# A change to a kernel

A Trainium2 kernel in raw Bass. Each change is traced through the code before it is run; then its result is given, and at the end why.

## The inputs

From the reference program:

~~~python
D_MODEL = 1024
BATCH = 1
SEQ = 256
DEPTH = 1
GRID_W = 64
CTX_LEN = 256
HGRN_HEADS = 4
HGRN_DK = 128
HGRN_DV = 128
HGRN_WIDTH = HGRN_HEADS * HGRN_DK
HGRN_CHUNK = 64
SGU_GROUPS = 4
SGU_CHUNK = 128
SGU_WIDTH = 512
SGU_GROUP_DIM = SGU_WIDTH // SGU_GROUPS
ROWS_PER_SGU_CHUNK = SGU_CHUNK // GRID_W
N_EXPERTS = 16
EXPERT_FF = 2048
CAPACITY_FACTOR = 2
N_MOD = 6
EPS = 1e-6
IN_COLS = 5 * HGRN_WIDTH + 2 * SGU_WIDTH + 2 * D_MODEL
GLA_HEADS = 4
GLA_DK = 128
GLA_DV = 256
GLA_KW = GLA_HEADS * GLA_DK
GLA_VW = GLA_HEADS * GLA_DV
GATE_RANK = 16
GATE_NORMALIZER = 16.0
GLA_CHUNK = 64
CONV_WIDTH = 1024
CONV_GROUPS = 8
CONV_K = 3
PLE_DIM = 256
SPLITS = [GLA_KW, GLA_KW, GLA_VW, GLA_VW, GATE_RANK,
          CONV_WIDTH, CONV_WIDTH, CONV_WIDTH, CONV_WIDTH,
          D_MODEL, D_MODEL]
IN_COLS_2 = sum(SPLITS)
_drawn_inputs = setup_inputs
def setup_inputs(seed=0):
    out = dict(first_inputs(seed))
    for name, value in second_inputs(seed + 1).items():
        if name != "x":
            out[name + "_2"] = value
    return out
def setup_inputs(seed=0):
    import zlib
    import numpy as np
    out = dict(_drawn_inputs(seed))
    spreads = {}
    factors = {'ctx': 7.957,
     'c_ctx': 7.812,
     'norm_ffn_w': 3.087,
     'hgrn_lb_logits': 6.969,
     'hgrn_norm_w': 5.081,
     'sgu_norm_w': 5.005,
     'sgu_b': 5.274,
     'b_merge_2': 8.0,
     'b_gk_2': 8.0,
     'gla_norm_g_2': 4.485,
     'norm_ple_g_2': 22.341}
    for name, (base, spread) in spreads.items():
        noise = np.random.default_rng([zlib.crc32(name.encode()), seed]).standard_normal(out[name].shape)
        drawn = base * np.exp(spread * noise) if base else spread * noise
        out[name] = __import__('jax').numpy.asarray(drawn.astype(out[name].dtype))
    for name, factor in factors.items():
        out[name] = (out[name] * factor).astype(out[name].dtype)
    return out
~~~

## The kernel

This version passes the check below. Parts that the changes do not touch are left out, as marked.

~~~python
from contextlib import ExitStack
import numpy as np
import concourse.bass as bass
from concourse import mybir
F32 = mybir.dt.float32
U8 = mybir.dt.uint8
FR = mybir.dt.float32r
ALU = mybir.AluOpType
ACT = mybir.ActivationFunctionType
AX = mybir.AxisListType.X
T = 256
D = 1024
NE = 16
EPS = 1e-6
SLOT = 2048
BASE, MORE, AUX = 5, 14, 6
# ... lines 17 to 33 left out
    def at(self, *event):
        return self.sem, self.value[event] if self.counted else self.step
# ... lines 36 to 40 left out
    wait_ge = then_inc = dma_start = activation = transpose = matmul
    tensor_tensor = tensor_scalar = scalar_tensor_tensor = tensor_tensor_scan = tensor_copy = matmul
    copy_predicated = tensor_reduce = reciprocal = memset = max = match_replace = preload_act_table_set = matmul
def program(nc, a, out):
    ctx = ExitStack()
    with ctx:
        names = []
        def signal(name, step=1):
            names.append(Signal(ctx.enter_context(nc.semaphore(name)), step))
            return names[-1]
        TOT = 52992
        ctx.enter_context(nc.sbuf_tensor("arena", [128, TOT], F32))
        arena = nc.sbuf_base - 4 * TOT
        pos = [0]
        def put(name, n, at=None, dtype=F32):
            o = pos[0] if at is None else at
            if at is None:
                pos[0] = o + (n + 7) // 8 * 8
            assert o + n <= TOT, (name, o, n)
            return nc.alloc_sbuf_tensor_at(name, [128, n], dtype, offset=arena + 4 * o)[:, :]
        def both(name, n, at=None):
            o = pos[0] if at is None else at
            return put(name, n, at), put(name + "_r", n, o, FR)
        v8 = lambda x: x.rearrange("p (k t) -> p k t", k=8)
        v4 = lambda x: x.rearrange("p (h t) -> p h t", h=4)
        v2 = lambda x: x.rearrange("p (i n) -> p i n", i=2)
        flat = lambda x: x.rearrange("p h t -> p (h t)")
        pair = lambda x, hh: flat(x[:, 2 * hh:2 * hh + 2, :])
        B = [ctx.enter_context(nc.psum_tensor(f"B{i}", [128, 512], F32))[:, :] for i in range(8)]
        slots_at = pos[0]
# ... lines 71 to 80 stand in the diff
        csil = put("csil", 256).rearrange("p (k r) -> p k r", k=8)
        mod = put("mod", 96).rearrange("p (m r) -> p m r", r=2)
        swm = put("swm", 16).rearrange("p (k r) -> p k r", r=2)
        swf = put("swf", 8)
        lbv_at = pos[0]
        lbv = put("lbv", 32)
        ctmp = put("ctmp", 64)
        wr = put("wr", 128).rearrange("p (k n) -> p k n", k=8)
        pos[0] += 32
        affk_at = pos[0]
        pos[0] += 64
        zone = pos[0]
        page = lambda i: zone + i * SLOT
        slots += [put(f"xslot{i}", SLOT, page(i)) for i in range(MORE)]
        HTh_at = zone
        HTh = v8(put("hh", 4096, dtype=FR))
        pt_at = pos[0]
        PT0 = put("PT", 2048)
        PT = PT0.rearrange("p (j h i) -> p j h i", j=2, h=4)
        kb_at = pos[0]
        kb, qT = v4(put("kb", 1024)), v4(put("qT", 1024))
        e_at = pos[0]
        EK, EQ = v4(put("EK", 1024)), v4(put("EQ", 1024))
        vx = v2(put("vx", 1024))
        St = put("St", 1024).rearrange("p (d n) -> p d n", d=2)
        HT0, HTl0 = both("h", 4096)
        HT, HTl = v8(HT0), v8(HTl0)
        WH = [put(f"whi{i}", 2048, dtype=FR) for i in range(3)]
        XC_at = pos[0]
        XC = v8(put("ctx", 2048))
        vc0 = put("vc", 1024)
        vc, gT = v2(vc0), v4(vc0)
        wtok_at = pos[0]
        wtok0, MGl0 = both("wtok", 2048)
        wtok, SB = v2(wtok0), v8(wtok0)
        bf_at = pos[0]
        bf0, oTh0 = both("bf", 1024)
        bb0, uTh0 = both("bb", 1024)
        kf0, oTl0 = both("kf", 1024)
        bf, bb, kf, oT = v4(bf0), v4(bb0), v4(kf0), v4(kf0)
        m_at = pos[0]
        MK, MQ = v4(put("MK", 1024)), v4(put("MQ", 1024))
        MGh = v8(put("mgh", 2048, XC_at, FR))
        u_at = pos[0]
        uT0, uTl0 = both("uT", 1024)
        uT = v4(uT0)
        oTh, oTl, uTh, uTl = v4(oTh0), v4(oTl0), v4(uTh0), v4(uTl0)
        svt = v2(put("svt", 1024))
        tmp = [put(f"tmp{i}", 512) for i in range(6)]
        wst = v4(put("wst", 512))
        bsb = v4(put("bsb", 512))
        assert pos[0] <= TOT
        wctx = SA = XC
        rmix = tmp[3]
        gate_buf = (tmp[0], tmp[3], wctx[:, 6:8, :].rearrange("p i t -> p (i t)"))
        MG, MGl = SB, v8(MGl0)
        for i, at in enumerate((XC_at, wtok_at, u_at, pt_at, HTh_at, HTh_at + SLOT)):
# ... lines 138 to 148 stand in the diff
        XS = [v8(put(f"xs{i}", 2048, page(14 + i))) for i in range(2)]
        sqn = v8(put("sqn", 2048, page(14)))
        pos[0] = page(16)
        Pm = put("pick", 1024).rearrange("p (i e s) -> p i e s", i=2, e=16)
        PR = put("pr", 256).rearrange("p (i r s) -> p i r s", i=2, r=4)
        Gt = put("gt", 256)
        sgm = put("sgm", 512)
        YE = put("ye", 1024)
        hid, hidT = put("hid", 512), put("hidT", 512)
        assert pos[0] <= page(18)
        pp0 = put("pp", 2048, page(18))
        affk = put("affk", 32, affk_at).rearrange("p (i n) -> p i n", i=2)
        gkw0, gkl_ = both("gkw", 128, lbv_at)
        gkh_ = put("gkh", 128, lbv_at + 128, FR)
        WH2 = [put(f"whj{i}", 2048, page(p), FR) for i, p in enumerate((14, 15, 0))]
        YH, YL = v8(put("yh", 2048, page(7), FR)), v8(put("yl", 2048, page(8), FR))
        SQ3 = put("sq3", 2048, page(9))
        vk0 = put("vk", 2048, page(10))
        vk = v2(vk0)
        sqa, sqb = v8(SQ3), v8(vk0)
        pos[0] = page(11)
        rs3, rt3, rr, gkl, wgk, rrc = (put(n_, m) for n_, m in (
            ("rs3", 256), ("rt3", 256), ("rr", 256), ("gkl", 256), ("wgk", 512), ("rrc", 8)))
        HNh = v8(put("hnh", 2048, page(12), FR))
        hn, hnl = both("hn", 2048, page(13))
        c2, c2l = both("c2", 2048, page(6))
        PT2, mg2l = both("PT2", 2048, page(1))
        UU0 = put("UU", 2048, page(2))
        UU, MGh2 = v8(UU0), v8(put("mgh2", 2048, page(2), FR))
        qq = put("qk", 2048, page(3))
        q2, k2 = v4(qq[:, 0:1024]), v4(qq[:, 1024:2048])
        K2_, Q2_ = v4(put("E2k", 1024, page(4))), v4(put("E2q", 1024, page(4) + 1024))
        o2h = v8(put("o2h", 2048, page(4), FR))
        MK2, MQ2 = v4(put("M2k", 1024, page(5))), v4(put("M2q", 1024, page(5) + 1024))
        GC = v8(put("GC", 2048, page(5)))
        GA = v8(put("GA", 2048, page(9)))
        C2h = v8(put("c2h", 2048, page(7), FR))
        o2_, o2l = both("o2", 2048, page(8))
        pos[0] = page(16)
# ... lines 188 to 196 left out
        one = ones[:, 0:1]
        onr = one.broadcast_to([128, 256])
# ... lines 199 to 222 left out
            (wide_tiles if key == "v2" else tiles)(key, a["w_in2"], c0, count)
        for c in range(4):
            tiles(("a2", c), a["wa2"], 256 * c, 1)
            tiles(("c2", c), a["wc2"], 256 * c, 1)
        tiles("wo2", a["wo2"], 0, 4)
        tiles("wpg", a["wpg"], 0, 4)
        NT = len(TILES)
        def tile_slot(n):
            return (n - SECOND) % BASE if n >= SECOND else n % BASE if n else BASE - 1
        def raw(n):
            return slots[tile_slot(n)][:, 0:TILES[n][1] * TILES[n][2]]
        def lo_(n):
            return slots_r[tile_slot(n)][:, 0:TILES[n][1] * TILES[n][2]]
        def hi_(n):
            return (WH[n % 3] if n < SECOND else WH2[(n - SECOND) % 3])[:, 0:TILES[n][1] * TILES[n][2]]
        kn8 = lambda x: x.rearrange("p (k n) -> p k n", k=8)
        kn_ = lambda x, n: x.rearrange("p (k n) -> p k n", k=TILES[n][1])
        LATER = [(q, k) for q in (1, 2) for k in range(8)]
        PIECES = {li: (2 * li, 2 * li + 1) for li in range(2, 8)}
        def ada_slot(q, k):
            if q == 0:
                return k if k < 4 else BASE + MORE + (2, 4, 5, 3)[k - 4]
            j = LATER.index((q, k))
            return BASE + MORE + (1 if j % 2 else 2 if j < 4 else 0)
        ada_row = lambda q: tmp[3 + q] if q else tmp[2]
        ada_src = lambda q, k: a["ada_w"][k * 128:(k + 1) * 128, q * 2048:(q + 1) * 2048]
        ada_two = lambda k, kn: a["ada_w"][k * 128:(k + kn) * 128, 0:2048].rearrange("(k p) (s c) -> p k s c", k=kn, s=2)
        ada_tail = [put(f"atail{i}", SLOT, at) for i, at in enumerate((kb_at, bf_at))]
        tail_at = lambda i: ada_tail[i // 2][:, i % 2 * 1024:i % 2 * 1024 + 1024].rearrange("p (k n) -> p k n", k=2)
        zone_at = lambda i: BASE + i
# ... lines 253 to 259 stand in the diff
        load_of = {t: load for load in LOADS for t in range(load[0], load[0] + load[1])}
        tile_page = lambda t: load_of[t][2]
        homes = {(n, r): put({1: "one", 2: "pair", 4: "four"}[n] + str(r), n * SLOT, page(17) if r == EXTRA else slots_at + r * SLOT if r < BASE else page(r - BASE))
                 for _, n, r in LOADS}
        def tile_at_page(t):
            t0, n, r = load_of[t]
            return homes[n, r][:, (t - t0) * SLOT:(t - t0 + 1) * SLOT]
        in_slot = lambda s, load: load[2] <= s < load[2] + load[1]
        def last_tile(s):
            return max(load[0] + load[1] - 1 for load in LOADS if in_slot(s, load))
        def before(load):
            t0, n, r = load
            earlier = [x[0] + s - x[2] for x in LOADS if x[0] < t0 for s in range(r, r + n) if in_slot(s, x)]
            return max(earlier) if earlier else None
        def expert_src(t, n):
            e_, m, k = t // 24, t % 24 // 8, t % 8
            if t < 24 and m == 2:
                return a["wd"][e_, 256 * k:256 * k + 512, :].rearrange("(p c) n -> p (c n)", c=4)
            if m == 2:
                rows = a["wd"][e_, 1024 * (k // 4):1024 * (k // 4) + 1024, :].rearrange("(p c) n -> p (c n)", c=8)
            else:
                rows = a["wu" if m else "wg"][e_, 512 * (k // 4):512 * (k // 4) + 512, :].rearrange("(p c) n -> p (c n)", c=4)
            return rows[:, k % 4 * SLOT:(k % 4 + n) * SLOT]
        wpp = put("wpp", SLOT, page(16)).rearrange("p (k n) -> p k n", k=2)
        pp_bank = (6, 2, 3, 5)
        first_bank = lambda k: (7, 1)[k % 2]
        pT = [put("pT0", 256, csil_at), put("pT1", 256, page(19))]
        units = [("q", i) for i in range(2)] + [("f", d, h) for d in range(2) for h in range(4)]
        units += [("v", i) for i in range(4)] + [("sv", h, i) for h in range(2) for i in range(2)]
        units += [(n_, i) for n_, m in (("u", 2), ("g", 2), ("A", 4), ("C", 4)) for i in range(m)]
        units += [(n_, c, i) for c in range(2) for n_ in "ab" for i in range(2)]
        units += [(n_, i) for n_, m in (("wo", 4), ("q2", 2), ("k2", 2)) for i in range(m)]
        units += [("v2", g, i) for g in range(2) for i in range(2)]
        units += [(n_, i) for n_ in ("cc", "xo", "cb", "zc", "zo", "ga", "gc") for i in range(4)]
        units += [(n_, c) for c in range(4) for n_ in ("a2", "c2")]
        units += [(n_, i) for n_ in ("wo2", "wpg") for i in range(4)]
# ... lines 296 to 312 left out
        p_ada, p_proj, p_sum, p_score, p_misc, p_exp, p_scat = (signal(n) for n in (
# ... lines 314 to 316 left out
        v_step, v_left, v_clamp, v_h, v_lvl, v_kq, v_keep, v_mid, v_x, v_moe, v_lo = (signal(n) for n in (
# ... lines 318 to 320 left out
        def sync(e):
# ... lines 322 to 334 left out
            for k in range(2, 8):
                ada_head(k)
                if k == 3:
                    e.dma_start(ident, a["ident"]).then_inc(*l_id())
# ... lines 339 to 361 left out
            e.dma_start(flat(bsb), a["sgu_b"].rearrange("(o g) t -> o (g t)", o=1).broadcast_to([128, 512])).then_inc(*l_bsb())
# ... lines 363 to 376 left out
                    ada(*LATER[j])
            for n in range(10, SECOND):
                li = n - BASE - NO["V", 0]
                if li == 1:
                    later(2)
                    later(3)
                e.wait_ge(*p_proj.at("tile", n - BASE))
                weights(n)
                if li == 1:
                    e.wait_ge(*p_misc.at("wtok", 1, 1))
                    ada(*LATER[4])
                    e.wait_ge(*p_misc.at("state", 1))
                    ada(*LATER[5])
                for j in PIECES.get(li, ()):
                    later(j + 2)
                if n == NO["A", 0] + BASE:
                    e.wait_ge(*p_misc.at("o", 3))
                    experts(0)
                    experts(2)
                if n == NO["A", 3] + BASE:
                    e.wait_ge(*v_mid.at("uT"))
                    experts(12)
                if n == NO["C", 2] + BASE:
                    experts(15)
                if n == NO["C", 3] + BASE:
                    experts(4)
                    experts(6)
            for t in [8, 9, 10, 16, 11, 17, 18, 20, 14] + [load[0] for load in LOADS if load[0] > 20]:
                load = load_of[t]
                if t == 8:
                    e.wait_ge(*p_proj.at("b", 1, 1))
# ... lines 408 to 413 stand in the diff
                elif t == 18:
# ... lines 415 to 420 stand in the diff
            for n in range(SECOND, NT):
                if n < SECOND + BASE:
                    e.wait_ge(*p_exp.at("tile", last_tile(tile_slot(n))))
                else:
                    e.wait_ge(*p_proj.at("tile", n - BASE))
                weights(n)
                if n == SECOND + BASE - 1:
                    e.wait_ge(*p_exp.at("tile", last_tile(zone_at(11))))
                    e.dma_start(wgk[0:16, :], a["w_gk2"]).then_inc(*l_gk())
            for c in range(4):
                e.wait_ge(*v_x.at("final", c))
                e.dma_start(out.rearrange("(k p) t -> p k t", p=128)[:, 2 * c:2 * c + 2, :], MG2[:, 2 * c:2 * c + 2, :]).then_inc(*stored())
            e.wait_ge(*stored.now())
        def scalar(e):
            e.dma_start(vec, a["vec"]).then_inc(*l_vec())
            e.preload_act_table_set("natural_log_exp_and_others")
            def hi(n):
                e.wait_ge(*tile_at(n))
                if SECOND <= n < SECOND + 3:
                    e.wait_ge(*p_exp.at("tile", 24 * NE - 9))
                elif n >= 3:
                    e.wait_ge(*p_proj.at("tile", n - 3))
                e.activation(hi_(n), raw(n), ACT.Copy).then_inc(*a_hi(n))
            def rstd(dst, src, n, *key):
                e.activation(dst, src, ACT.Ln, bias=vc_("eps"), scale=1.0 / n).then_inc(*a_left(*key))
                e.wait_ge(*a_left.now())
                e.activation(dst, dst, ACT.Exp, scale=-0.5).then_inc(*a_norm(*key))
            def sigmoid(x, *key):
                e.wait_ge(*v_clamp.at(*key))
                e.activation(x, x, ACT.Exp, scale=-1.0).then_inc(*a_step())
                e.wait_ge(*a_step.now())
# ... lines 452 to 528 left out
            def states():
                for d in range(2):
                    for i in range(2):
                        e.wait_ge(*p_misc.at("wtok", d, i))
                        e.activation(wtok[:, i, 512 * d:512 * d + 512], B[4 + i], ACT.Copy).then_inc(*a_left("wtok", d, i))
                for d in range(2):
                    e.wait_ge(*p_misc.at("state", d))
# ... lines 536 to 547 left out
            def work(li):
# ... lines 549 to 555 left out
                elif li < 4:
# ... lines 557 to 562 left out
                elif li < 6:
# ... lines 564 to 567 left out
                elif li < 8:
# ... lines 569 to 619 left out
            rstd(rsc[:, 0:2], B[4][:, 0:2], D, "ffn")
            e.wait_ge(*v_moe.at("logits"))
            e.activation(affk, affk, ACT.Exp).then_inc(*a_step("aff"))
            for c in (1, 0):
                for i in range(2):
                    e.wait_ge(*p_misc.at("xt", c))
                    e.activation(H2k[:, i, 512 * c:512 * c + 512].rearrange("p (k q) -> p k q", k=4), B[2 * c + i].rearrange("p (q k) -> p k q", k=4),
                                 ACT.Copy, scale=rsc[:, i:i + 1]).then_inc(*a_left("h2k", c, i))
            def gather_first(k):
                e.wait_ge(*p_misc.at("gather first", k))
                e.activation(XF[:, k, :], B[first_bank(k)][:, 0:32], ACT.Identity, bias=ffp[:, 8 + k:9 + k], scale=ffp[:, k:k + 1]).then_inc(*a_moe("xs first", k))
            def gather(half, k):
                b, c0 = gather_bank(half, k), 0 if half else 32
                e.wait_ge(*p_misc.at("gather", half, k))
                e.activation(XS[half][:, k, c0:256], B[b][:, 0:256 - c0], ACT.Identity, bias=ffp[:, 8 + k:9 + k], scale=ffp[:, k:k + 1]).then_inc(*a_moe("xs", half, k))
            def pp_left(c):
                e.wait_ge(*p_misc.at("pp", c))
# ... lines 637 to 639 left out
            for x in range(NE):
# ... lines 641 to 645 left out
                if x == 0:
                    e.wait_ge(*p_exp.at("tile", last_tile(EXTRA)))
# ... lines 648 to 652 left out
                e.wait_ge(*p_exp.at("hidT", x))
# ... lines 654 to 660 left out
                e.wait_ge(*p_exp.at("tile", 24 * x + 23))
# ... lines 662 to 667 left out
            e.wait_ge(*p_exp.at("tile", 24 * NE - 9))
# ... lines 669 to 795 left out
        def vector(e):
# ... lines 797 to 838 left out
            def ada_rows(q):
                o = mod[:, 16 * q:16 * q + 16, :].rearrange("p (j c) r -> p j c r", j=4)
                i0 = B[1].rearrange("p (c j r) -> p j c r", c=4, j=4)
                bias = vc_("ada_b", 16 * q, 16).rearrange("p (j c o) -> p j c o", j=4, o=1).broadcast_to([128, 4, 4, 2])
# ... lines 843 to 845 left out
            nb = vc_("nmix", 0, 8).rearrange("p (k o) -> p k o", o=1).broadcast_to([128, 8, 2])
# ... lines 847 to 925 left out
            for u, (d, h) in enumerate(gate_of):
# ... lines 927 to 943 left out
                if u == 0:
                    e.wait_ge(*g_misc.at("ones"))
# ... lines 946 to 950 left out
            def elements(li, rest=None):
# ... lines 952 to 969 left out
                rf = F_[:, :, 0, s - 1:s].broadcast_to([128, n, s])
                rb = B_[:, :, 1, 0:1].broadcast_to([128, n, s])
                e.tensor_tensor(K_[:, :, 0, :], rf, F_[:, :, 0, :], ALU.subtract).then_inc(*v_step())
                e.tensor_tensor(K_[:, :, 1, :], rb, B_[:, :, 1, :], ALU.subtract).then_inc(*v_lvl(li))
                if li == 0:
# ... lines 975 to 977 left out
                    e.tensor_tensor(Q1[:, :, 1, :], F1[:, :, 1, :], F1[:, :, 0, s1 - 1:s1].broadcast_to([128, n1, s1]), ALU.subtract).then_inc(*v_step())
                    e.tensor_tensor(Q1[:, :, 0, :], B1[:, :, 0, :], B1[:, :, 1, 0:1].broadcast_to([128, n1, s1]), ALU.subtract).then_inc(*v_lvl("q", 1))
# ... lines 980 to 986 left out
            def scores(li):
                s = LEVELS[li]
                for j in range(2):
# ... lines 990 to 999 left out
                    else:
                        m = msk[:, li - 1, :].rearrange("p (o i) -> p o i", o=1).broadcast_to([128, 4, 128])
# ... lines 1002 to 1027 left out
            def work(li):
                if li < 2:
                    pass
                elif li < 4:
                    for i in range(2):
                        gelu(svt[:, i, 256 * (li - 2):256 * (li - 2) + 256], B_of["sv", li - 2, i][:, 0:256], 256, 2 - 2 * i, "sv", li - 2, i)
                elif li < 6:
                    gelu(pair(uT, li - 4), B_of["u", li - 4], 512, 2 - 2 * (li - 4), "u", li - 4)
                elif li < 8:
# ... lines 1037 to 1058 left out
            for i in range(2):
# ... lines 1060 to 1065 left out
                e.tensor_tensor(v4(sv), v4(sv), ss.rearrange("p (g o) -> p g o", o=1).broadcast_to([128, 4, 128]), ALU.mult).then_inc(*v_mid("sv", i))
            gates("A", 1)
            for h in (1, 3):
                e.wait_ge(*p_misc.at("o", h))
# ... lines 1070 to 1080 left out
            for g in range(4):
                pv = B[4 + g // 2][:, 256 * (g % 2):256 * (g % 2) + 256].rearrange("p (i t) -> p i t", i=2)
                bs = bsb[:, g:g + 1, :].broadcast_to([128, 2, 128])
                m = tmp[3][:, 256 * (g % 2):256 * (g % 2) + 256].rearrange("p (i t) -> p i t", i=2)
                e.wait_ge(*p_misc.at("sgu", g // 2))
# ... lines 1086 to 1098 left out
            e.scalar_tensor_tensor(ffs[:, 0:8], mod[:, 32:40, 0], 1.0, vc_("nffn", 0, 8), ALU.add, ALU.mult).then_inc(*v_step())
            e.tensor_copy(ffs[:, 8:16], mod[:, 24:32, 0]).then_inc(*v_step())
            e.wait_ge(*v_step.now())
            e.wait_ge(*l_wr.at())
            for w, at in ((wrs, 0), (wrb, 8)):
                e.tensor_tensor(w, wr, ffs[:, at:at + 8].rearrange("p (k o) -> p k o", o=1).broadcast_to([128, 8, 16]), ALU.mult).then_inc(*v_mid("router", at))
            e.wait_ge(*v_mid.at("router", 8))
            e.tensor_reduce(wrb_sum, wrb.rearrange("p k n -> p n k"), AX, ALU.add).then_inc(*v_mid("router sum"))
            for i in range(4):
                gates("C", i)
            for c in range(2):
                for which, Gt_, name in ((0, SA, "a"), (1, SB, "b")):
                    if which and c == 0:
                        lo(NO[("a", c), 0] + 3)
                    if c and not which:
                        e.wait_ge(*p_misc.at("ffp"))
                        e.tensor_copy(ffp, B[4][:, 0:16]).then_inc(*v_left("ffp"))
                        e.wait_ge(*p_misc.at("lgb"))
                        e.tensor_copy(lgb, B[5][:, 0:16]).then_inc(*v_left("lgb"))
# ... lines 1118 to 1138 left out
                if db in (1, 3, 5):
                    e.wait_ge(*a_step.at("ffn", db))
                    e.tensor_tensor(sqn[:, db - 1, :], sqn[:, db - 1, :], sqn[:, db, :], ALU.add).then_inc(*v_step("ffn pair", db))
                if db == 6:
                    e.wait_ge(*a_step.at("ffn", 6))
                if db in (3, 5, 6):
                    e.wait_ge(*v_step.now())
                    e.tensor_tensor(sqn[:, 0, :], sqn[:, 0, :], sqn[:, db // 2 * 2, :], ALU.add).then_inc(*v_step("ffn sum", db))
            bc = lambda x: x.rearrange("p (i o) -> p i o", o=1).broadcast_to([128, 2, 16])
            e.wait_ge(*p_misc.at("logits"))
            e.wait_ge(*a_norm.at("ffn"))
            e.wait_ge(*v_left.at("lgb"))
            for i in range(2):
                e.scalar_tensor_tensor(affk[:, i, :], B[5][:, 16 * i:16 * i + 16], rsc[:, i:i + 1], lgb, ALU.mult, ALU.add).then_inc(*v_left("logits", i))
            e.wait_ge(*v_left.now())
            e.tensor_reduce(sm[:, 0:2], affk, AX, ALU.max).then_inc(*v_step())
            e.wait_ge(*v_step.now())
            e.tensor_tensor(affk, affk, bc(sm[:, 0:2]), ALU.subtract).then_inc(*v_moe("logits"))
            e.wait_ge(*a_step.at("aff"))
            e.tensor_reduce(sm[:, 2:4], affk, AX, ALU.add).then_inc(*v_step())
            e.wait_ge(*v_step.now())
            e.reciprocal(sm[:, 4:6], sm[:, 2:4]).then_inc(*v_step())
            e.wait_ge(*v_step.now())
            e.tensor_tensor(affk, affk, bc(sm[:, 4:6]), ALU.mult).then_inc(*v_moe("aff"))
            w16 = wk_[0:16, :]
            e.wait_ge(*p_misc.at("aff"))
            for r in range(4):
                values_in = w16 if r else B[5][0:16, 0:256]
                e.max(m8[0:16, 8 * r:8 * r + 8], values_in).then_inc(*v_step())
                e.wait_ge(*v_step.now())
                e.match_replace(w16, m8[0:16, 8 * r:8 * r + 8], values_in, -1.0).then_inc(*(v_step() if r else v_left("aff")))
# ... lines 1170 to 1178 stand in the diff
            io = lambda n: iot.rearrange("p (o s) -> p o s", o=1).broadcast_to([128, n, 32])
            e.wait_ge(*p_misc.at("pp", "upper rows"))
            e.tensor_tensor(Pm[:, :, 0, :], io(2), posk[:, :, 0:1].broadcast_to([128, 2, 32]), ALU.is_equal).then_inc(*v_moe("pick first"))
            for hf, es in ((0, slice(1, 8)), (1, slice(8, 16))):
                for i in range(2):
                    n = es.stop - es.start
                    e.tensor_tensor(Pm[:, i, es, :], io(n), posk[:, i, es].rearrange("p (n o) -> p n o", o=1).broadcast_to([128, n, 32]),
                                    ALU.is_equal).then_inc(*v_moe("pick", hf, i))
            def add_up(x):
                for db in range(8):
                    e.wait_ge(*p_scat.at(x, db // 2))
                    if x:
                        e.wait_ge(*v_x.at("added", x - 1, db))
                    e.scalar_tensor_tensor(XX[:, db, :], B[scat_bank(x, db // 2)][:, 256 * (db % 2):256 * (db % 2) + 256], mod[:, 40 + db, 0:1],
                                           XX[:, db, :], ALU.mult, ALU.add).then_inc(*v_x("added", x, db))
                    if x == NE - 1:
                        v_x.name("moe", db)
                        if db:
                            y_lo(db - 1)
            def y_lo(k):
                e.wait_ge(*a_h.at("y", k))
                e.scalar_tensor_tensor(YL[:, k, :], XX[:, k, :], swf[:, k:k + 1], YH[:, k, :].bitcast(F32), ALU.mult, ALU.subtract).then_inc(*v_h("y", k))
            for x in range(NE):
                if x:
                    add_up(x - 1)
                e.wait_ge(*p_exp.at("tile", 24 * x + 7))
                e.tensor_scalar(sgm, B[0], -43.0, None, ALU.max).then_inc(*v_clamp("expert", x))
                e.wait_ge(*a_sig.at("expert", x))
                e.tensor_tensor(sgm, sgm, B[0], ALU.mult).then_inc(*v_moe("gate", x))
                e.wait_ge(*v_moe.now())
                e.wait_ge(*p_exp.at("tile", 24 * x + 15))
                e.tensor_tensor(hid, sgm, B[1], ALU.mult).then_inc(*v_moe("hid", x))
# ... lines 1211 to 1215 left out
                e.wait_ge(*p_exp.at("tile", 24 * x + 23))
                if x == NE - 1:
                    e.tensor_copy(YE[:, 512:768], B[4][:, 0:256]).then_inc(*v_moe("y first", x))
                    e.tensor_copy(YE[:, 768:1024], B[4][:, 256:512]).then_inc(*v_moe("y", x))
                else:
                    e.tensor_copy(YE[:, 512:1024], B[4]).then_inc(*v_moe("y", x))
# ... lines 1222 to 1242 left out
            rr2 = rr.rearrange("p (o t) -> p o t", o=1).broadcast_to([128, 2, 256])
# ... lines 1244 to 1250 left out
            e.wait_ge(*p_misc.at("rr"))
            e.tensor_copy(rrc[:, 0:2], B[5].rearrange("p (i t) -> p i t", i=4)[:, 0:2, 0]).then_inc(*v_step("rrc"))
            e.wait_ge(*p_misc.at("z"))
# ... lines 1254 to 1268 left out
            def elements2(s):
                n = 1024 // (2 * s)
                bv, Kv, Qv = split(b2, s), split(K2_, s), split(Q2_, s)
                r = bv[:, :, 0, s - 1:s].broadcast_to([128, n, s])
# ... lines 1273 to 1310 left out
            e.tensor_tensor(K4[:, :, 1:4, :], bc4[:, :, 1:4, :], bc4[:, :, 0:3, 63:64].broadcast_to([128, 4, 3, 64]), ALU.subtract).then_inc(*v_lvl("leaf"))
# ... lines 1312 to 1322 left out
            for j in range(2):
                lm = msk[:, 8, :].rearrange("p (o i) -> p o i", o=1).broadcast_to([128, 4, 128])
# ... lines 1325 to 1334 left out
            for hh in range(4):
# ... lines 1336 to 1348 left out
                e.wait_ge(*p_misc.at("attend", hh))
# ... lines 1350 to 1380 left out
            for i, (name, hh) in enumerate(gates2):
                if i == 0:
                    e.wait_ge(*v_step.at("att", 0))
                elif i >= 2:
# ... lines 1385 to 1402 left out
            for c in range(4):
# ... lines 1404 to 1410 left out
                e.wait_ge(*p_misc.at("attend", 3))
# ... lines 1412 to 1433 left out
            rs_2 = rs3.rearrange("p (o t) -> p o t", o=1).broadcast_to([128, 2, 256])
# ... lines 1435 to 1484 left out
            rt_2 = rt3.rearrange("p (o t) -> p o t", o=1).broadcast_to([128, 2, 256])
# ... lines 1486 to 1488 left out
        def gpsimd(e):
            e.memset(ones, 1.0).then_inc(*g_misc("ones"))
# ... lines 1491 to 1493 left out
            def elements(li):
# ... lines 1495 to 1500 left out
                rf = F_[:, :, 0, s - 1:s].broadcast_to([128, n, s])
                rb = B_[:, :, 1, 0:1].broadcast_to([128, n, s])
                if li == 0:
                    e.wait_ge(*v_step.at("b", 1, 3))
                elif li >= 2:
# ... lines 1506 to 1512 left out
            for x in range(NE):
                if x == 0:
                    e.wait_ge(*v_moe.at("pick", 1, 1))
                    e.wait_ge(*p_misc.at("pp", 0))
                else:
                    e.wait_ge(*p_scat.at("g", x - 1))
                e.tensor_tensor(PR, Pm[:, :, x:x + 1, :].broadcast_to([128, 2, 4, 32]),
                                affk[:, :, x:x + 1].rearrange("p i (n o) -> p i n o", o=1).broadcast_to([128, 2, 4, 32]), ALU.mult).then_inc(*g_misc("pr", x))
                y = x + 1
                if y in LOOPED:
                    if y - 2 in LOOPED:
                        e.wait_ge(*p_exp.at("tile", 24 * (y - 2) + 15))
# ... lines 1525 to 1527 left out
            e.wait_ge(*p_exp.at("tile", last_tile(zone_at(1))))
            e.memset(PT2, 0.0).then_inc(*g_misc("PT2"))
        def tensor(e):
# ... lines 1531 to 1550 left out
            def ada_rows(q):
                e.wait_ge(*v_mid.at("row", q))
                bank(1)
                for c in range(4):
                    mm = e.transpose(B[1][:, 128 * c:128 * c + 128], ada_row(q)[:, 128 * c:128 * c + 128], ident)
# ... lines 1556 to 1605 left out
            def ada_rows_of(part, cs):
                e.wait_ge(*v_mid.at("row", 0, part))
                for c in cs:
                    mm = e.transpose(B[1][:, 128 * c:128 * c + 128], ada_row(0)[:, 128 * c:128 * c + 128], ident)
                mm.then_inc(*p_ada("rows", 0, part))
                left[1] = v_mid.at("mod", 0, part, 1)
            def idle(n):
                for _ in range(n):
                    e.matmul(B[7][:, 0:128], ident, ident, start=True, stop=True)
            for k in range(8):
# ... lines 1616 to 1621 left out
                if k == 1:
                    e.wait_ge(*v_h.at("squares", "x"))
                    e.wait_ge(*g_misc.at("ones"))
                    e.matmul(bank(7)[:, 256:512], ones, tmp[1][:, 256:512], start=True, stop=True).then_inc(*p_sum("mix", "x"))
# ... lines 1626 to 1649 left out
            def context_sum():
                bank(4)
                e.wait_ge(*v_h.at("squares", "ctx"))
                e.matmul(B[4][:, 0:256], ones, tmp[1][:, 0:256], start=True, stop=True).then_inc(*p_sum("mix", "ctx"))
# ... lines 1654 to 1693 left out
            def states():
                e.wait_ge(*v_mid.at("w", 1, 3))
                for d in range(2):
                    for i in range(2):
                        bank(4 + i)
                        for h in range(4):
                            mm = e.transpose(B[4 + i][:, half(h)], wctx[:, 4 * d + h, half(i)], ident)
                        mm.then_inc(*p_misc("wtok", d, i))
                        left[4 + i] = a_left.at("wtok", d, i)
                for d in range(2):
# ... lines 1704 to 1709 left out
                    mm.then_inc(*p_misc("state", d))
# ... lines 1711 to 1724 left out
            def wide(n, half_k, t0, ah, al, bank_last, *key):
# ... lines 1726 to 1740 left out
                elif bank_last:
# ... lines 1742 to 1744 left out
            def work(li):
# ... lines 1746 to 1753 left out
                elif li < 4:
# ... lines 1755 to 1758 left out
                elif li < 6:
                    two("u", li - 4, NO["U", li - 4], hx, hxl, v_left)
                elif li < 8:
# ... lines 1762 to 1778 left out
            for h in range(4):
# ... lines 1780 to 1790 left out
                if h % 2:
                    mm.then_inc(*p_misc("o", h))
                    left[6 + h // 2] = v_left.at("o", h)
            gates("A", 2)
            for h in (1, 3):
                bank(4 + h // 2)
                e.wait_ge(*a_step.at("o", h))
                e.matmul(B[4 + h // 2], ones, tmp[2 + h // 2], start=True, stop=True).then_inc(*p_sum("o", h))
                left[4 + h // 2] = a_left.at("o", h)
            gates("A", 3)
            for g in range(4):
# ... lines 1802 to 1809 left out
                if g % 2:
                    mm.then_inc(*p_misc("sgu", g // 2))
# ... lines 1812 to 1816 left out
            for b_ in range(4):
                for hf in range(4):
                    mm = e.matmul(B[4][32 * hf:32 * hf + 32, 0:16].rearrange("p (m q b) -> p b m q", m=2, b=4)[:, b_], ident[:, b_::4],
                                  ffs.rearrange("p (m q h) -> p h m q", m=2, h=4)[:, hf], start=True, stop=True)
            mm.then_inc(*p_misc("ffp"))
            left[4] = v_left.at("ffp")
            bank(5)
            e.matmul(B[5][:, 0:16], ones, wrb_sum, start=True, stop=True).then_inc(*p_misc("lgb"))
            left[5] = v_left.at("lgb")
# ... lines 1826 to 1838 left out
            def routed(k):
# ... lines 1840 to 1844 left out
                if k == 7:
                    mm.then_inc(*p_misc("logits"))
            def turned(c):
                bank(2 * c)
                bank(2 * c + 1)
                for k in range(4 * c, 4 * c + 4):
                    for i in range(2):
                        mm = e.transpose(B[2 * c + i][:, half(k % 4)], XX[:, k, half(i)], ident)
                mm.then_inc(*p_misc("xt", c))
            def squares(k):
                for i in range(2):
                    mm = e.matmul(B[4][:, i:i + 1], sqn[:, k, half(i)], ones[:, 0:1], start=k == 0 and i == 0, stop=k == 7 and i == 1)
                return mm
            for c in range(4):
# ... lines 1859 to 1877 left out
                elif c == 1:
# ... lines 1879 to 1882 left out
                elif c < 3:
# ... lines 1884 to 1910 left out
            left[5] = v_left.at("logits", 1)
# ... lines 1912 to 1914 left out
                    left[2 * c + i] = a_left.at("h2k", c, i)
            def keep_on(times, b=7):
                bank(b)
                for _ in range(times):
                    e.matmul(B[b][:, 0:128], ident, ident, start=True, stop=True)
            def pp_products(c, k):
                if k == 0:
                    bank(pp_bank[c])
                for db in (2 * c, 2 * c + 1):
                    pp_product(db, k)
            def pp_product(db, k):
                b = pp_bank[db // 2]
                mm = e.matmul(B[b][:, 256 * (db % 2):256 * (db % 2) + 256], wpp[:, k, half(db)], pT[k], start=k == 0 and db % 2 == 0, stop=k == 1 and db % 2 == 1)
                if k == 0 and db == 7:
                    mm.then_inc(*p_misc("pp", "upper rows"))
                if k == 1 and db % 2:
                    mm.then_inc(*p_misc("pp", db // 2))
                    left[b] = a_left.at("pp", db // 2)
            e.wait_ge(*l_pp.at())
            e.wait_ge(*l_pT.at(1))
            pp_products(0, 0)
            bank(5)
            e.wait_ge(*v_moe.at("aff"))
            for i in range(2):
                mm = e.transpose(B[5][0:16, half(i)], affk[:, i, :], ident)
            mm.then_inc(*p_misc("aff"))
            left[5] = v_left.at("aff")
            for k in range(2):
                for c in range(1, 4):
                    pp_products(c, k)
# ... lines 1945 to 1951 stand in the diff
            def gather_first(k):
                b = first_bank(k)
                bank(b)
                if k == 0:
                    e.wait_ge(*v_moe.at("pick first"))
                    e.wait_ge(*a_left.at("h2k", 0, 1))
                for i in range(2):
                    mm = e.matmul(B[b][:, 0:32], H2k[:, i, half(k)], Pm[:, i, 0, :], start=i == 0, stop=i == 1)
                mm.then_inc(*p_misc("gather first", k))
                left[b] = a_moe.at("xs first", k)
            def gather(hf, k):
                b, c0 = gather_bank(hf, k), 0 if hf else 32
                bank(b)
                if k == 0:
                    e.wait_ge(*v_moe.at("pick", hf, 1))
                for i in range(2):
                    mm = e.matmul(B[b][:, 0:256 - c0], H2k[:, i, half(k)], Pm[:, i, 8 * hf + c0 // 32:8 * hf + 8, :], start=i == 0, stop=i == 1)
                mm.then_inc(*p_misc("gather", hf, k))
                left[b] = a_moe.at("xs", hf, k)
            gather_first(0)
            def scatter(x):
                e.wait_ge(*a_moe.at("g", x))
                if x < NE - 1:
                    e.wait_ge(*a_moe.at("y", x))
                    e.wait_ge(*v_moe.at("y", x))
                for q in range(4):
                    if x == NE - 1:
                        e.wait_ge(*(a_moe, v_moe)[q // 2].at("y" if q % 2 else "y first", x))
                    b = scat_bank(x, q)
                    bank(b)
                    for j in range(2):
# ... lines 1983 to 1990 left out
            def up(x, m, b):
                bank(b)
                for k in range(8):
# ... lines 1994 to 2005 left out
                    for j in range(4):
                        tokens = XS[x // 8][:, k, 32 * (x % 8):32 * (x % 8) + 32] if x else XF[:, k, :]
                        mm = e.matmul(B[b][32 * j:32 * j + 32, :], tokens, columns(t, j), start=k == 0, stop=k == 7)
                    mm.then_inc(*p_exp("tile", t))
                    if m == 0 and x and k == 3:
                        scatter(x - 1)
            def gates_of(x):
                up(x, 0, 0)
                left[0] = v_moe.at("gate", x)
                e.wait_ge(*g_misc.at("pr", x))
                bank(7)
                for i in range(2):
                    mm = e.transpose(B[7][:, half(i)], PR[:, i, :, :].rearrange("p r s -> p (r s)"), ident)
# ... lines 2019 to 2021 left out
                left[1] = v_moe.at("hid", x)
# ... lines 2023 to 2025 left out
                e.wait_ge(*v_moe.at("hid", x))
                bank(2)
                for c in range(4):
                    mm = e.transpose(B[2][:, half(c)], hid[:, c::4], ident)
                mm.then_inc(*p_exp("hidT", x))
                left[2] = a_moe.at("hidT", x)
            def down(x):
# ... lines 2033 to 2037 left out
                for j in range(4):
# ... lines 2039 to 2051 left out
                    mm.then_inc(*p_exp("tile", t + 1))
                    p_exp.name("tile", t)
# ... lines 2054 to 2058 left out
                left[4] = v_moe.at("y", x)
            def pair(i):
# ... lines 2061 to 2068 left out
                def looped_scatter(x):
                    e.wait_ge(*turn(a_moe, "y", x))
                    e.wait_ge(*turn(v_moe, "y", x))
# ... lines 2072 to 2078 left out
                def looped_up(x, m):
                    for k in range(8):
# ... lines 2081 to 2085 left out
                        mm.then_inc(*p_exp("tile", t))
                        if m == 0 and k == 3:
                            looped_scatter(x - 1)
                def looped_gates(x):
                    e.wait_ge(*turn(g_misc, "tokens", x))
                    e.wait_ge(*turn(v_moe, "gate", x - 1))
                    looped_up(x, 0)
                    e.wait_ge(*turn(g_misc, "pr", x))
                    for h in range(2):
                        mm = e.transpose(B[7][:, half(h)], PR[:, h, :, :].rearrange("p r s -> p (r s)"), ident)
                    mm.then_inc(*p_scat("g", x))
                    e.wait_ge(*turn(v_moe, "hid", x - 1))
                    looped_up(x, 1)
                    e.wait_ge(*turn(v_moe, "hid", x))
                    for c in range(4):
                        mm = e.transpose(B[2][:, half(c)], hid[:, c::4], ident)
                    mm.then_inc(*p_exp("hidT", x))
                def looped_down(x):
                    e.wait_ge(*turn(a_moe, "hidT", x))
                    for j in range(4):
# ... lines 2106 to 2112 left out
                        mm.then_inc(*p_exp("tile", t + 1))
                        p_exp.name("tile", t)
# ... lines 2115 to 2123 left out
            else:
                begun = p_exp.n, p_scat.n
# ... lines 2126 to 2130 left out
                for signal, n in zip((p_exp, p_scat), begun):
                    signal.n += (TURNS - 1) * (signal.n - n)
            z = LOOPED[-1]
            left.update({0: v_moe.at("gate", z), 1: v_moe.at("hid", z), 2: a_moe.at("hidT", z), 3: a_moe.at("y", z - 1), 4: v_moe.at("y", z - 1),
# ... lines 2135 to 2137 left out
            p_exp.name("last")
            second(e, left, bank, next_bank, two, mm3, wide, half, keep_on)
        def second(e, left, bank, next_bank, two, mm3, wide, half, keep_on):
# ... lines 2141 to 2190 left out
            for name, b, sq in (("fn1", 4, sqa), ("fn2", 5, sqb)):
                bank(b)
                e.wait_ge(*v_mid.at("sqa" if b == 4 else "sqb"))
                e.matmul(B[b][:, 0:256], ones, sq[:, 0, :], start=True, stop=True).then_inc(*p_sum(name))
# ... lines 2195 to 2198 left out
            for i in range(2):
                mm = e.transpose(B[5][:, half(i)], rr[:, half(i)], ident)
            mm.then_inc(*p_misc("rr"))
# ... lines 2202 to 2207 left out
            mm.then_inc(*p_misc("z"))
# ... lines 2209 to 2243 left out
            for hh in range(4):
# ... lines 2245 to 2255 left out
                mm.then_inc(*p_misc("attend", hh))
                left[b] = v_left.at("attend", hh)
            for hh in range(4):
                two("cb", hh, NO["cb", hh], hh_, hl_, v_left)
                if hh < 2:
                    bank(4 + hh)
                    for h in (2 * hh, 2 * hh + 1):
                        e.wait_ge(*v_mid.at("att", h))
                        mm = e.matmul(B[4 + hh][:, 256 * (h % 2):256 * (h % 2) + 256], ones, tp2[2 + h][:, 0:256], start=True, stop=True)
# ... lines 2265 to 2293 left out
            e.matmul(B[4][:, 0:256], ones, sqa[:, 0, :], start=True, stop=True).then_inc(*p_sum("ple"))
# ... lines 2295 to 2305 left out
            e.matmul(B[5][:, 0:256], ones, sqb[:, 0, :], start=True, stop=False)
            keep_on(6, 4)
            for c in (1, 2):
                e.wait_ge(*v_mid.at("fin", c))
                e.matmul(B[5][:, 0:256], ones, sqb[:, 2 * c, :], start=False, stop=False)
            e.wait_ge(*a_step.at("fin", 6))
            e.matmul(B[5][:, 0:256], ones, sqb[:, 6, :], start=False, stop=False)
            keep_on(1, 4)
            e.wait_ge(*a_step.at("fin", 7))
            e.matmul(B[5][:, 0:256], ones, sqb[:, 7, :], start=False, stop=True).then_inc(*p_sum("fin"))
# ... lines 2316 to 2335 left out
def pack(inp):
# ... lines 2337 to 2350 left out
    return dict(
        vec=f(vec), msk=np.ascontiguousarray(masks.reshape(128, 1152)), ident=np.eye(128, dtype=np.float32),
# ... lines 2353 to 2372 left out
~~~

## The check

Each version is built for the chip and then run in the instruction-level simulator with its race detector on. The run must end, and the outputs must be finite and agree with the reference within bounds. A version can fail by a data race, a semaphore race, a deadlock, NaN or inf, wrong values, a read of memory that it has not written, or a refusal by the build. The simulator fills memory that was never written with NaN and refuses most reads of bytes that still belong to an earlier tile.

## Change 1, to the kernel above

~~~diff
--- before.py
+++ after.py
@@ -71,10 +71,12 @@
         slots, slots_r = zip(*[both(f"wslot{i}", SLOT) for i in range(BASE)])
         slots, slots_r = list(slots), list(slots_r)
         XX = v8(put("x", 2048))
+        vec_at = pos[0]
         vec = put("vec", VN)
         ones = put("ones", 128)
         ident = put("ident", 128)
         iot = put("iota", 32)
+        masks_at = pos[0]
         cms = put("masks", 288)
         msk = cms.bitcast(U8).rearrange("p (s i) -> p s i", s=9)
         csil_at = pos[0]
@@ -138,11 +140,11 @@
             slots.append(put(f"aslot{i}", SLOT, at))
         pos[0] = page(12)
         wrs, wrb = (put(n_, 128).rearrange("p (k n) -> p k n", k=8) for n_ in ("wrs", "wrb"))
-        ffs, ffp, lgb, rsc = put("ffs", 16), put("ffp", 16), put("lgb", 16), put("rsc", 8)
-        wrb_sum = put("wrbsum", 16)
-        af, wk_ = put("af", 256), put("wk", 256)
-        m8, sm = put("m8", 32), put("sm", 64)
-        XF = put("xf", 256).rearrange("p (k s) -> p k s", k=8)
+        ffs, ffp, lgb, rsc, wrb_sum = (put(n_, m, page(19) + o) for n_, m, o in (
+            ("ffs", 16, 256), ("ffp", 16, 272), ("lgb", 16, 288), ("rsc", 8, 304), ("wrbsum", 16, 312)))
+        wk_ = put("wk", 256, lbv_at)
+        m8, sm = put("m8", 32, masks_at + 256), put("sm", 64, vec_at)
+        XF = put("xf", 256, masks_at).rearrange("p (k s) -> p k s", k=8)
         TK = [put(f"tk{i}", 256).rearrange("p (k s) -> p k s", k=8) for i in range(2)]
         assert pos[0] <= page(13)
         H2k = v2(put("h2k", 2048, page(13)))
@@ -253,7 +255,7 @@
         EXTRA = BASE + MORE + AUX
         LOADS = [(2 * i, 2, r) for i, r in enumerate((zone_at(2), zone_at(4), zone_at(0), zone_at(6)))] + [(8 + i, 1, i) for i in range(4)] + [(12, 2, EXTRA)]
         LOADS += [(14, 1, zone_at(14)), (15, 1, zone_at(15)), (16, 1, zone_at(8)), (17, 1, zone_at(9)), (18, 2, zone_at(10))]
-        LOADS += [(20, 1, 4)] + [(t, 1, zone_at(i)) for t, i in zip(range(21, 26), (2, 3, 4, 5, 0))] + [(26, 2, zone_at(6))]
+        LOADS += [(20, 1, 4), (21, 1, zone_at(12))] + [(t, 1, zone_at(i)) for t, i in zip(range(22, 26), (2, 3, 4, 5))] + [(26, 2, zone_at(6))]
         for t in range(28, 24 * NE, 4):
             r = zone_at(8) if t == 24 * NE - 4 else (0, zone_at(8), zone_at(0), zone_at(4))[(t - 28) // 4 % 4]
             LOADS += [(t, 2, r), (t + 2, 2, r + 2)] if t < 36 or t >= 24 * NE - 8 else [(t, 4, r)]
@@ -408,6 +410,8 @@
                     e.dma_start(wpp, a["wpp"].rearrange("(k p) n -> p k n", p=128)).then_inc(*l_pp())
                     for k in range(2):
                         e.dma_start(pT[k], a["pT"][128 * k:128 * k + 128, :]).then_inc(*l_pT(k))
+                if t == 36:
+                    e.wait_ge(*p_misc.at("ranks"))
                     e.dma_start(kn8(gkw0), a["w_in2"].rearrange("(k p) n -> p k n", p=128)[:, :, 3072:3088]).then_inc(*l_gw())
                 if t in (9, 10, 11):
                     e.wait_ge(*p_proj.at("tile", SECOND - BASE + t - 8))
@@ -415,6 +419,8 @@
                     e.wait_ge(*p_proj.at("wo", 3))
                 elif t == 14:
                     e.wait_ge(*p_sum.at("ffn"))
+                elif t == 21:
+                    e.wait_ge(*p_misc.at("logits"))
                 elif before(load) is not None:
                     e.wait_ge(*p_exp.at("tile", before(load)))
                 experts(t)
@@ -1170,9 +1176,10 @@
                 e.wait_ge(*(v_step.now() if r else v_left.now()))
             e.tensor_scalar(w16, w16, 0.0, None, ALU.is_lt).then_inc(*v_step())
             e.wait_ge(*v_step.now())
-            e.tensor_tensor_scan(af[0:16, :], ones[0:16, 0:1].broadcast_to([16, 256]), w16, 0.0, ALU.mult, ALU.add).then_inc(*v_step())
+            counts = B[4][0:16, 256:512]
+            e.tensor_tensor_scan(counts, ones[0:16, 0:1].broadcast_to([16, 256]), w16, 0.0, ALU.mult, ALU.add).then_inc(*v_step())
             e.wait_ge(*v_step.now())
-            e.tensor_tensor(af[0:16, :], af[0:16, :], w16, ALU.mult).then_inc(*v_moe("ranks"))
+            e.tensor_tensor(w16, counts, w16, ALU.mult).then_inc(*v_moe("ranks"))
             e.wait_ge(*p_misc.at("ranks"))
             posk = B[4][:, 0:32].rearrange("p (i n) -> p i n", i=2)
             e.wait_ge(*l_iot.at())
@@ -1945,7 +1952,7 @@
             e.wait_ge(*v_moe.at("ranks"))
             bank(4)
             for i in range(2):
-                mm = e.transpose(B[4][:, 16 * i:16 * i + 16], af[0:16, half(i)], ident[0:16, 0:16])
+                mm = e.transpose(B[4][:, 16 * i:16 * i + 16], wk_[0:16, half(i)], ident[0:16, 0:16])
             mm.then_inc(*p_misc("ranks"))
             left[4] = v_moe.at("pick", 1, 1)
             keep_on(2)
~~~

### Trace

**Step 1. The hunks in order.**
- Layout: names `vec_at` and `masks_at`.
- Page 12: `ffs`, `ffp`, `lgb`, `rsc`, `wrb_sum` move to page(19)+256..328. `af` goes. `wk_` moves to `lbv_at`, `m8` to `masks_at + 256`, `sm` to `vec_at`, `XF` to `masks_at`. `TK` now sits at page(12)+256..768.
- LOADS: tile 21 goes to zone page 12. Tiles 22..25 go to zone pages 2..5.
- Sync: the `gkw0` DMA moves from t == 8 to t == 36, behind `p_misc "ranks"`.
- Sync: tile 21 waits for `p_misc "logits"`.
- Vector: the scan writes `B[4][0:16, 256:512]`, and the product goes to `w16`.
- Tensor: the rank transposes read `wk_`.

**Step 2. Space for page(19)+328.** Slots take 5*2048 = 10240 words and `x` brings that to 12288. From `ones` to the gap before `zone` there are 128+128+32+288+256+96+16+8+32+64+128+32+64 = 1272. So zone = 13560 + VN (rounded), page(19) = 52472 + VN, and the end is 52800 + VN against 52992. This fits if VN ≤ 192. VN is in a left-out line; the printed uses (`ada_b` 48, `nmix` 8, `nffn` 8, `eps`) stay far below that. In bytes the unknown remainder is 768 - 4*VN. No failure is shown.

**Step 3. Does page(19)+256.. belong to anyone?** From zone, the first-layer buffers up to `St` end at 12288, `h` at 16384, WH at 22528, XC at 24576, `vc` at 25600, wtok at 27648, bf/bb/kf at 30720, MK/MQ at 32768, uT at 33792, svt at 34816, tmp at 37888, wst at 38400, and bsb at 38912 = 19*2048. So bsb ends exactly at page(19). `pT[1]` takes page(19)+0..256, and the new buffers start at 256. Offsets 256, 272, 288, 304 and 312 with sizes 16, 16, 16, 8 and 16 do not overlap. Closed.

**Step 4. `wk_` at `lbv_at`.** It covers lbv 32 + ctmp 64 + wr 128 + 32 = 256 words and stops at `affk_at`. `wr` is read by the vector multiplies into `wrs` and `wrb`, followed by `e.wait_ge(*v_mid.at("router", 8))`, well before `match_replace` writes `w16`. The other claimants are `gkw0` and `gkl_` (+0..128) and `gkh_` (+128..256). The `gkw0` DMA now waits for `p_misc "ranks"`, raised by the last transpose that reads `wk_`. Load 36 exists (28, 30, 32, 34, 36), so the DMA is issued once, and `gkh_` derives from it. Nothing before ranks needs gkw or any load queued behind that wait, so no cycle forms. Closed.

**Step 5. The scan in PSUM.** The VectorE may write PSUM with a 4-byte dtype, and `counts` is F32. The product has one PSUM and one SBUF input, within the limit of one PSUM tensor input that the Trainium skill's page "PSUM — Partial Sum Buffer" gives. The scan is followed by `e.wait_ge(*v_step.now())`. Bank 4 last held the ffn sums, read by ScalarE in `rstd`; the vector engine waited for `a_norm "ffn"`. The PE writes B[4] next after `v_moe "ranks"`, and the printed pp banks are 6, 2, 3, 5. The transposes write columns 0..32, and `posk` reads them. Closed for the printed lines.

**Step 6. Tile 21 at page 12.** Page 12 starts at zone + 24576: `vc` (gT) and the first half of wtok (SB, MG). `wrs` and `wrb` cover its first 256 words. `logits` is raised by `routed(7)`, after the wo products and the `lgb` product that follows `router sum`, so those reads are over. Tile 22's `before` is tile 0, 23's is 1, 24's is 2 and 25's is 3; load 36 over pages 0..3 waits for tile 23. `homes` gains `one17`, which is page(12). These close.

**Step 7. TK against tile 21.** TK0 and TK1 lie inside tile 21's page. Pool writes tokens for y = x + 1 in LOOPED; for x = 1 the only printed wait is `p_scat "g", 0`, which precedes `down(0)`. If LOOPED began at 2, that write would meet tile 21 before the PE reads it. If it begins at 3, `g, 1` follows `down(0)`, because `up(1, 0)` issues `scatter(0)` at k = 3 and the transpose comes after it. LOOPED and lines 1525 to 1527 are left out. This stays a possible race, not a shown one.

**Step 8. `sm` on `vec`.** The words touched are 0..5 in printed lines, of 64 reserved. Later reads of `vec` include `vc_("eps")`, at a column that is not printed. `ada_b` alone takes 48 columns and is used before. The column order is left out, so nothing is claimed.

**Step 9. `XF` and `m8` on the masks.** `cms` is 288 words, so `msk` has 9 masks of 128 bytes = 32 words each. Masks 0..7 are words 0..255, which `XF` overwrites on all partitions through `a_moe("xs first", k)`. Mask 8 is words 256..287, exactly `m8`, written on partitions 0..15 by `e.max(m8[0:16, 8 * r:8 * r + 8], ...)` for r = 0..3, covering all 32 words. Are the masks dead by then? First-layer scores use `msk[:, li - 1, :]` and are finished. But the second layer holds `lm = msk[:, 8, :]...broadcast_to([128, 4, 128])`, after `v_lvl("leaf")`, long after the experts. Its rows 0..15 now hold the bytes of float affinities. The unchanged sync code had no need to load the masks twice, and no hunk adds a reload.

**Step 10. Effect.** With key positions on the partitions, rows 0..15 of each 128-block take a predicate from float bytes, mostly nonzero. For a leaf level of 64-token pieces, leaf scores would be copied where they belong to other pieces or to future keys, and zero bytes drop valid ones. That bends attention broadly. The bytes are written, so there is no unwritten read. The write and this read are both on the vector queue with many waits between, so there is no race. The scores copied are ordinary finite values; overflow is possible but not indicated.

**Step 11. Ranking.** The lost mask 8 follows from printed lines on every schedule. The TK overlap depends on a left-out bound, and would surface earlier as a race if LOOPED begins at 2. The eviction of every resident of page 12 alive during expert 0 fits TK being written only later. The forecast is finite but wrong values from the second layer's attention, with a data race as the next candidate.

Verdict before the run: it gives wrong values (chance of passing: 12 in 100).

### Result

The version read memory that it had not written, or went out of bounds.

~~~text
RuntimeError: Attempt to read data for sbuf tensor masks_64 (id: 22) accessed memory that's potentially conflicting with
  - m8_137 (line 60, 
~~~

## Trying a fix

Step 9 found this: the refused read of `masks_64` is that of `msk[:, 8, :]`, and the named `m8_137` is the tile placed at `masks_at + 256`. The message is cut after "line 60,". `m8` needs words dead through the second layer; those under `XF` add no space.

~~~diff
--- before.py
+++ after.py
@@ -144,5 +144,5 @@
             ("ffs", 16, 256), ("ffp", 16, 272), ("lgb", 16, 288), ("rsc", 8, 304), ("wrbsum", 16, 312)))
         wk_ = put("wk", 256, lbv_at)
-        m8, sm = put("m8", 32, masks_at + 256), put("sm", 64, vec_at)
+        m8, sm = put("m8", 32, masks_at), put("sm", 64, vec_at)
         XF = put("xf", 256, masks_at).rearrange("p (k s) -> p k s", k=8)
         TK = [put(f"tk{i}", 256).rearrange("p (k s) -> p k s", k=8) for i in range(2)]
~~~

Mask 8 stays intact. The last `match_replace` reads `m8` before `v_moe "ranks"`; `XF` is written only after the rank transposes, `pick first` and `gather_first`, so sharing words 0..31 is ordered, and no total grows. The first-layer masks there are already finished. The remaining risks are a left-out second-layer read of masks 0..7, which `XF` overwrites, and a late read of the `vec` words under `sm`. Chance of passing: 77 in 100.

The patched version passed the check.

The run confirms that `m8` can share words 0..31 of `XF` and that no second-layer read of `masks` or `vec` is refused. It does not show which left-out lines order `TK` against tile 21, and the patched version was not run on a chip. The patch cures the fault: mask 8 is left alone, no wait is added, and every move of the change is kept, with only `m8` at another offset.

## Why change 1 failed

The check's text says that the simulator refuses most reads of bytes that still belong to an earlier tile. Here the read goes through `masks`, while the bytes of mask 8 belong to `m8`, which `e.max` has written since the masks were loaded. Overlapping addresses alone are not refused: the patched version still lays `XF` and `m8` over masks that the first layer has finished with. Before the change `m8` lay on page 12, away from the masks, so the masks, which no printed line reloads, stayed whole until `lm`.

A chip would be harmed too: by the code, rows 0..15 of mask 8 would hold affinity bytes and select wrong scores. Not run.

The trace in hindsight. Step 9 found the cause: "Its rows 0..15 now hold the bytes of float affinities." Step 10 then missed the refusal: "The bytes are written, so there is no unwritten read." The bytes are indeed written, but a read of written bytes can still be refused: the check also goes by ownership, and `put` gives `masks` and `m8` separate tensors by `alloc_sbuf_tensor_at`. The refusal came before any value could be compared. Step 11 ranked wrong values first for the same reason.

The possible race of step 7 is no fault that the check finds: the patched version still has `TK` and tile 21 on page 12, and it passes. What orders them is in left-out lines. The same run answers the open question of step 8: `sm` stays on `vec`, and no read is refused. The sums of steps 2 and 3 recount correctly.

To carry over. When a buffer is laid over a constant loaded once, look for every read of the covered words that comes after the buffer is written, however late. If one remains with no reload between, this checker refuses most such reads by ownership before wrong values are compared. Words of the constant that are never read again may be covered if the new write is ordered after their last read, as `XF` covers masks 0..7.
